# Hybrid layer: chunked gated linear attention and gated short convolution

A Trainium2 kernel in Tile, and a series of changes to it. Each change is traced through the code, then its result is given.

The kernel loads `xT` in eight steps, scales it into `xh` with a remainder `xl`, and takes the gate rank and the first two key projections in the same loop; a `ones` matmul then sums the squares for `rstd`. Weight tiles of `w_t` stream in the order of `TILE_ORDER`, one tile ahead, through four buffers each of `raw`, `whi` and `wlo`, and every projection from these tiles sums three matmul products into one or two of eight PSUM banks. For each of four heads `decay` and `gla_a` to `gla_e` build 64-token chunk decays, scores for pairs of chunks, running states and the normed output, interleaved with projections on TensorE while VectorE, ScalarE and GpSimd do the elementwise work. The convolution branch and the `w_o` product in four column blocks follow, with the post norm and the residual last. Tile inserts the semaphores and hands out slots by tag.

## The reference

~~~python
import jax, jax.numpy as jnp
from jax import lax
import numpy as np
D_MODEL = 2048
BATCH = 1
SEQ = 512
DEPTH = 1
N_META = 16
D_MIX = D_MODEL
GLA_WIDTH = D_MIX // 2
CONV_WIDTH = D_MIX - GLA_WIDTH
GLA_HEADS = 4
GLA_HEAD_V = GLA_WIDTH // GLA_HEADS
GLA_HEAD_K = GLA_HEAD_V // 2
GLA_KEY = GLA_HEADS * GLA_HEAD_K
GATE_RANK = 16
GATE_TAU = 16.0
CHUNK = 64
CONV_K = 3
EPS = 1e-6
PROJ_SIZES = (GLA_KEY, GLA_KEY, GLA_WIDTH, GLA_WIDTH, GATE_RANK,
              CONV_WIDTH, CONV_WIDTH, CONV_WIDTH, CONV_WIDTH)
D_PROJ = sum(PROJ_SIZES)
SPLIT_POINTS = tuple(int(s) for s in np.cumsum(PROJ_SIZES)[:-1])
kernel_name = 'hymba_gla_shortconv_hybrid'
def rmsnorm(x, gain):
    xf = x.astype(jnp.float32)
    y = xf * lax.rsqrt(jnp.mean(xf * xf, axis=-1, keepdims=True) + EPS)
    return (y * gain.astype(jnp.float32)).astype(x.dtype)
def gla_chunked(q, k, v, log_a):
    bsz, L, H, DK = q.shape
    DV = v.shape[-1]
    pad = (-L) % CHUNK
    padf = lambda t: jnp.pad(t, ((0, 0), (pad, 0), (0, 0), (0, 0)))
    q, k, v, log_a = padf(q), padf(k), padf(v), padf(log_a)
    n_chunks = (L + pad) // CHUNK
    rs = lambda t: t.reshape(bsz, n_chunks, CHUNK, H, t.shape[-1])
    q, k, v, log_a = rs(q), rs(k), rs(v), rs(log_a)
    b = jnp.cumsum(log_a, axis=2)
    b_mid = b[:, :, CHUNK // 2 - 1:CHUNK // 2]
    b_last = b[:, :, -1:]
    q_in = q * jnp.exp(b - b_mid)
    k_in = k * jnp.exp(b_mid - b)
    scores = jnp.einsum('bnihd,bnjhd->bnhij', q_in, k_in)
    causal = jnp.tril(jnp.ones((CHUNK, CHUNK), dtype=bool))
    scores = jnp.where(causal, scores, 0.0)
    o_intra = jnp.einsum('bnhij,bnjhe->bnihe', scores, v)
    k_state = k * jnp.exp(b_last - b)
    upd = jnp.einsum('bnchd,bnche->nbhde', k_state, v)
    decay = jnp.exp(b_last[:, :, 0]).transpose(1, 0, 2, 3)
    def step(state, xs):
        u, a = xs
        return a[..., None] * state + u, state
    s0 = jnp.zeros((bsz, H, DK, DV), dtype=q.dtype)
    _, s_prev = lax.scan(step, s0, (upd, decay))
    o_inter = jnp.einsum('bnchd,nbhde->bnche', q * jnp.exp(b), s_prev)
    o = (o_intra + o_inter).reshape(bsz, n_chunks * CHUNK, H, DV)
    return o[:, pad:]
def causal_dwconv(u, w):
    L = u.shape[1]
    up = jnp.pad(u, ((0, 0), (CONV_K - 1, 0), (0, 0)))
    y = w[0] * up[:, 0:L]
    for i in range(1, CONV_K):
        y = y + w[i] * up[:, i:i + L]
    return y
def hybrid_layer(h, g_pre, w_in, w_gate_up, b_gate, g_gla_out, w_conv, w_out, g_post):
    bsz, L, _ = h.shape
    xn = rmsnorm(h, g_pre)
    p = xn @ w_in
    q, k, v, z_gla, r, hc, gate_b, gate_c, z_conv = jnp.split(p, SPLIT_POINTS, axis=-1)
    log_a = jax.nn.log_sigmoid((r @ w_gate_up + b_gate).astype(jnp.float32)) / GATE_TAU
    heads = lambda t, d: t.reshape(bsz, L, GLA_HEADS, d).astype(jnp.float32)
    o = gla_chunked(heads(q, GLA_HEAD_K) * (GLA_HEAD_K ** -0.5), heads(k, GLA_HEAD_K),
                    heads(v, GLA_HEAD_V), log_a.reshape(bsz, L, GLA_HEADS, GLA_HEAD_K))
    o = rmsnorm(o, g_gla_out).reshape(bsz, L, GLA_WIDTH).astype(h.dtype)
    y_gla = o * jax.nn.silu(z_gla)
    y_conv = gate_b * causal_dwconv(gate_c * hc, w_conv) * jax.nn.silu(z_conv)
    y = jnp.concatenate([y_gla, y_conv], axis=-1) @ w_out
    return h + rmsnorm(y, g_post)
def setup_inputs(seed: int = 0) -> dict:
    key = jax.random.key(seed)
    ks = jax.random.split(key, 11)
    f32 = jnp.float32
    x = jax.random.normal(ks[0], (BATCH, SEQ, D_MODEL), f32)
    meta_tokens = jax.random.normal(ks[1], (N_META, D_MODEL), f32)
    norm_pre = 1.0 + 0.02 * jax.random.normal(ks[2], (DEPTH, D_MODEL), f32)
    w_in = jax.random.normal(ks[3], (DEPTH, D_MODEL, D_PROJ), f32) * D_MODEL ** -0.5
    w_gate_up = jax.random.normal(ks[4], (DEPTH, GATE_RANK, GLA_KEY), f32) * GATE_RANK ** -0.5
    b_gate = 0.1 * jax.random.normal(ks[5], (DEPTH, GLA_KEY), f32)
    gla_out_norm = 1.0 + 0.02 * jax.random.normal(ks[6], (DEPTH, GLA_HEAD_V), f32)
    conv_w = jax.random.normal(ks[7], (DEPTH, CONV_K, CONV_WIDTH), f32) * CONV_K ** -0.5
    w_out = jax.random.normal(ks[8], (DEPTH, D_MIX, D_MODEL), f32) * D_MIX ** -0.5
    norm_post = 1.0 + 0.02 * jax.random.normal(ks[9], (DEPTH, D_MODEL), f32)
    return {'x': x, 'meta_tokens': meta_tokens, 'norm_pre': norm_pre, 'w_in': w_in,
            'w_gate_up': w_gate_up, 'b_gate': b_gate, 'gla_out_norm': gla_out_norm,
            'conv_w': conv_w, 'w_out': w_out, 'norm_post': norm_post}
def reference(x, meta_tokens, norm_pre, w_in, w_gate_up, b_gate, gla_out_norm,
              conv_w, w_out, norm_post):
    bsz = x.shape[0]
    meta = jnp.broadcast_to(meta_tokens.astype(x.dtype)[None], (bsz, N_META, D_MODEL))
    h = jnp.concatenate([meta, x], axis=1)
    for layer in range(DEPTH):
        h = hybrid_layer(h, norm_pre[layer], w_in[layer], w_gate_up[layer], b_gate[layer],
                         gla_out_norm[layer], conv_w[layer], w_out[layer], norm_post[layer])
    return h[:, N_META:]
_drawn_inputs = setup_inputs
def setup_inputs(seed=0):
    import zlib
    import numpy as np
    out = dict(_drawn_inputs(seed))
    spreads = {}
    factors = {}
    for name, (base, spread) in spreads.items():
        noise = np.random.default_rng([zlib.crc32(name.encode()), seed]).standard_normal(out[name].shape)
        drawn = base * np.exp(spread * noise) if base else spread * noise
        out[name] = __import__('jax').numpy.asarray(drawn.astype(out[name].dtype))
    for name, factor in factors.items():
        out[name] = (out[name] * factor).astype(out[name].dtype)
    return out
~~~

## The kernel

This version passes the check below.

~~~python
from contextlib import ExitStack
import numpy as np
import concourse.bass as bass
import concourse.tile as tile
from concourse import mybir
from concourse._compat import with_exitstack
F32 = mybir.dt.float32
F32R = F32
U32 = mybir.dt.uint32
AF = mybir.ActivationFunctionType
ALU = mybir.AluOpType
P = 128
D = 2048
KT = D // P
NM = 16
S = 512
L = NM + S
HALF = L // 2
H = 4
DV = 256
RANK = 16
CH = 64
NP = S // P
EPS = 1e-6
TAU = 16.0
U0 = 12
UH = (L - U0) // 2
GRAN = 8 * P
@with_exitstack
def hymba_kernel(ctx, tc, xT, x, g_pre, w_r, w_t, w_up, b_gate, g_gla, w_conv, w_o, g_post, out):
    nc = tc.nc
    PSUM = bass.MemoryType.PSUM
    const = ctx.enter_context(tc.tile_pool(name="const", bufs=1))
    ygp = ctx.enter_context(tc.tile_pool(name="ygp", bufs=1))
    wp = ctx.enter_context(tc.tile_pool(name="wp", bufs=4))
    ps = ctx.enter_context(tc.tile_pool(name="ps", bufs=8, space=PSUM))
    xp_cm = tc.tile_pool(name="xp", bufs=1, side="right")
    xp = xp_cm.__enter__()
    def bank(name):
        return ps.tile([P, 512], F32, tag="bank", name=name)
    gp = const.tile([P, KT], F32, name="gp")
    nc.scalar.dma_start(gp, g_pre)
    wr_raw = const.tile([P, KT, RANK], F32, name="wr_raw")
    nc.scalar.dma_start(wr_raw, w_r)
    wup = const.tile([2 * RANK, H * P], F32, name="wup")
    nc.scalar.dma_start(wup[0:RANK], w_up)
    nc.scalar.dma_start(wup[RANK:2 * RANK], w_up)
    bg = const.tile([P, H], F32, name="bg")
    nc.scalar.dma_start(bg, b_gate)
    gg = const.tile([P, 2], F32, name="gg")
    nc.scalar.dma_start(gg, g_gla)
    wc = const.tile([P, 8, 3], F32, name="wc")
    nc.scalar.dma_start(wc, w_conv)
    ones = const.tile([P, P], F32, name="ones")
    nc.gpsimd.memset(ones, 1.0)
    ident = const.tile([P, P], F32, name="ident")
    nc.gpsimd.memset(ident, 0.0)
    nc.gpsimd.affine_select(out=ident, in_=ident, compare_op=ALU.not_equal, fill=1.0, base=0,
                            pattern=[[-1, P]], channel_multiplier=1)
    mask = const.tile([P, P], F32, name="mask")
    nc.gpsimd.affine_select(out=mask, in_=ones, compare_op=ALU.is_ge, fill=0.0, base=0,
                            pattern=[[1, P]], channel_multiplier=-1)
    nc.gpsimd.memset(mask[0:CH, CH:P], 0.0)
    keep = const.tile([P, L], F32, name="keep")
    nc.gpsimd.memset(keep, 1.0)
    nc.gpsimd.memset(keep[:, 0:1], 0.0)
    nc.gpsimd.memset(keep[:, NM:].rearrange("p (c t) -> p c t", t=CH)[:, :, 0:1], 0.0)
    epst = const.tile([P, 1], F32, name="epst")
    nc.gpsimd.memset(epst, EPS)
    xh = xp.tile([P, KT, L], F32R, name="xh")
    xl = xp.tile([P, KT, L], F32R, name="xl")
    rstd = const.tile([P, L], F32, name="rstd")
    rstd2 = const.tile([P, L], F32, name="rstd2")
    wr2 = const.tile([P, KT, 2 * RANK], F32R, name="wr2")
    nc.scalar.copy(wr2[:, :, 0:RANK], wr_raw)
    nc.vector.tensor_tensor(out=wr2[:, :, RANK:], in0=wr_raw, in1=wr2[:, :, 0:RANK].bitcast(F32),
                            op=ALU.subtract)
    def split(raw, shape, pool=None):
        pool = pool or wp
        hi = pool.tile(shape, F32R, tag="whi", name="whi")
        lo = pool.tile(shape, F32R, tag="wlo", name="wlo")
        nc.scalar.copy(hi, raw)
        nc.vector.tensor_tensor(out=lo, in0=raw, in1=hi.bitcast(F32), op=ALU.subtract)
        return hi, lo
    def load_gran(i, g):
        raw = wp.tile([P, 8, P], F32, tag="raw", name="raw")
        nc.sync.dma_start(raw, w_t[i, :, 8 * g:8 * g + 8, :])
        return split(raw, [P, 8, P])
    def load_tile(i):
        return [load_gran(i, g) for g in range(2)]
    def mm(out_, lhsT, rhs, start, stop):
        nc.tensor.matmul(out_, lhsT, rhs, start=start, stop=stop)
    HALVES = (slice(0, HALF), slice(HALF, L))
    UHALVES = (slice(U0, U0 + UH), slice(U0 + UH, L))
    MAIN = (slice(NM, L),)
    def proj_k(pts, wt, kt, tok):
        hi, lo = wt[kt // 8]
        k = kt % 8
        first, last = kt == 0, kt == KT - 1
        for n, t in enumerate(tok):
            mm(pts[n][:, 0:t.stop - t.start], hi[:, k, :], xh[:, kt, t], first, False)
        for n, t in enumerate(tok):
            mm(pts[n][:, 0:t.stop - t.start], hi[:, k, :], xl[:, kt, t], False, False)
        for n, t in enumerate(tok):
            mm(pts[n][:, 0:t.stop - t.start], lo[:, k, :], xh[:, kt, t], False, last)
    def proj(wt, tok, name):
        pts = [bank(f"{name}_{n}") for n in range(len(tok))]
        for kt in range(KT):
            proj_k(pts, wt, kt, tok)
        return pts
    order = []
    for kind in ("k0", "k1", "q0", "v0", "v1", "q1", "v2", "v3", "k2", "q2", "v4", "v5",
                 "k3", "q3", "v6", "v7"):
        order.append(kind)
    order += [f"z{j}" for j in range(8)]
    for j in range(8):
        order += [f"h{j}", f"c{j}", f"b{j}", f"s{j}"]
    assert order == TILE_ORDER
    loaded = {}
    def want(i):
        if i < len(order) and i not in loaded:
            loaded[i] = load_tile(i)
    nxt = [0]
    def next_proj(name, tok):
        i = nxt[0]
        assert order[i] == name
        nxt[0] += 1
        want(i)
        want(i + 1)
        return proj(loaded.pop(i), tok, name)
    with tc.tile_pool(name="ini", bufs=2, reuse_waits="tile") as ini:
        acc = ini.tile([P, L], F32, name="acc", bufs=1)
        r_ps = [bank("r0"), bank("r1")]
        k_ps = [[bank("k00"), bank("k01")], [bank("k10"), bank("k11")]]
        for c in range(KT // 2):
            xr = ini.tile([P, 2, L], F32, name="xr", bufs=4)
            nc.sync.dma_start(xr, xT[:, 2 * c:2 * c + 2, :])
            if c in (0, 2):
                for i in (0, 1):
                    loaded.setdefault(i, []).append(load_gran(i, c // 2))
            for k in range(2):
                kt = 2 * c + k
                nc.vector.tensor_scalar(out=xh[:, kt, :], in0=xr[:, k, :], scalar1=gp[:, kt:kt + 1],
                                        scalar2=None, op0=ALU.mult)
                nc.vector.scalar_tensor_tensor(out=xl[:, kt, :], in0=xr[:, k, :],
                                               scalar=gp[:, kt:kt + 1],
                                               in1=xh[:, kt, :].bitcast(F32),
                                               op0=ALU.mult, op1=ALU.subtract)
            sq = ini.tile([P, 2, L], F32, name="sq", bufs=2)
            nc.gpsimd.tensor_tensor(out=sq, in0=xr, in1=xr, op=ALU.mult)
            if c == 0:
                nc.vector.tensor_tensor(out=acc, in0=sq[:, 0, :], in1=sq[:, 1, :], op=ALU.add)
            else:
                nc.vector.tensor_tensor(out=acc, in0=acc, in1=sq[:, 0, :], op=ALU.add)
                nc.vector.tensor_tensor(out=acc, in0=acc, in1=sq[:, 1, :], op=ALU.add)
            for k in range(2):
                kt = 2 * c + k
                for n, t in enumerate(HALVES):
                    mm(r_ps[n][0:2 * RANK, 0:HALF], wr2[:, kt, :], xh[:, kt, t], kt == 0, False)
                for n, t in enumerate(HALVES):
                    mm(r_ps[n][0:2 * RANK, 0:HALF], wr2[:, kt, :], xl[:, kt, t], False, kt == KT - 1)
                for j in range(2):
                    proj_k(k_ps[j], loaded[j], kt, HALVES)
        loaded.pop(0), loaded.pop(1)
        nxt[0] = 2
        want(2)
        for n, t in enumerate(HALVES):
            st = bank(f"st{n}")
            mm(st[:, 0:HALF], ones, acc[:, t], True, True)
            nc.scalar.activation(rstd[:, t], st[:, 0:HALF], AF.Sqrt, bias=epst, scale=1.0 / D)
        nc.vector.reciprocal(rstd, rstd)
        nc.vector.tensor_tensor(out=rstd2, in0=rstd, in1=rstd, op=ALU.mult)
    rmain = rstd[:, NM:]
    ygh = ygp.tile([P, 8, S], F32R, name="ygh")
    ygl = ygp.tile([P, 8, S], F32R, name="ygl")
    def split_y(y, yh, yl, j):
        nc.scalar.copy(yh[:, j, :], y)
        nc.gpsimd.tensor_tensor(out=yl[:, j, :], in0=y, in1=yh[:, j, :].bitcast(F32), op=ALU.subtract)
    def chunks(ap):
        return ap.rearrange("p (c t) -> p c t", t=CH)
    with tc.tile_pool(name="gla", bufs=1, reuse_waits="tile") as gla:
        r32 = gla.tile([2 * RANK, L], F32, name="r32")
        for n, t in enumerate(HALVES):
            nc.vector.tensor_tensor(out=r32[:, t], in0=r_ps[n][0:2 * RANK, 0:HALF],
                                    in1=rstd[0:2 * RANK, t], op=ALU.mult)
        kn, qn, vt = {}, {}, {}
        def evac_k(h, pts):
            kn[h] = gla.tile([P, L], F32, tag="kn", name="kn", bufs=2)
            for n, t in enumerate(HALVES):
                nc.vector.tensor_tensor(out=kn[h][:, t], in0=pts[n][:, 0:HALF], in1=rstd[:, t],
                                        op=ALU.mult)
        evac_k(0, k_ps[0])
        evac_k(1, k_ps[1])
        sT = gla.tile([P, NP, P], F32, name="sT")
        nc.gpsimd.memset(sT, 0.0)
        st = {}
        on = gla.tile([P, 8, S], F32, name="on")
        def decay(h):
            B = gla.tile([P, L], F32, name="B")
            a = gla.tile([P, L], F32, name="a")
            for n, t in enumerate(HALVES):
                zp = bank(f"zp{h}{n}")
                mm(zp[:, 0:HALF], wup[:, h * P:(h + 1) * P], r32[:, t], True, True)
                nc.scalar.activation(a[:, t], zp[:, 0:HALF], AF.Abs, bias=bg[:, h:h + 1])
                nc.vector.tensor_scalar(out=B[:, t], in0=zp[:, 0:HALF], scalar1=bg[:, h:h + 1],
                                        scalar2=0.0, op0=ALU.add, op1=ALU.min)
            nc.scalar.activation(a, a, AF.Exp, scale=-1.0)
            nc.scalar.activation(a, a, AF.Ln, bias=1.0)
            nc.gpsimd.tensor_tensor(out=a, in0=B, in1=a, op=ALU.subtract)
            nc.vector.tensor_tensor_scan(out=B, data0=keep, data1=a, initial=0.0,
                                         op0=ALU.mult, op1=ALU.add)
            e_q = gla.tile([P, S], F32, name="e_q")
            e_k = gla.tile([P, S], F32, name="e_k")
            e_s = gla.tile([P, L], F32, name="e_s")
            e_d = gla.tile([P, S], F32, name="e_d")
            dec = gla.tile([P, 8], F32, name="dec")
            Bm = chunks(B[:, NM:])
            nc.vector.tensor_tensor(out=chunks(e_q), in0=Bm,
                                    in1=Bm[:, :, CH // 2 - 1:CH // 2].broadcast_to([P, 8, CH]),
                                    op=ALU.subtract)
            nc.vector.tensor_tensor(out=chunks(e_s[:, NM:]),
                                    in0=Bm[:, :, CH - 1:CH].broadcast_to([P, 8, CH]), in1=Bm,
                                    op=ALU.subtract)
            nc.vector.tensor_tensor(out=e_s[:, 0:NM], in0=B[:, NM - 1:NM].broadcast_to([P, NM]),
                                    in1=B[:, 0:NM], op=ALU.subtract)
            nc.scalar.activation(e_k, e_q, AF.Exp, scale=-1.0 / TAU)
            nc.scalar.activation(e_q, e_q, AF.Exp, scale=1.0 / TAU)
            nc.scalar.activation(e_s, e_s, AF.Exp, scale=1.0 / TAU)
            nc.scalar.activation(e_d, B[:, NM:], AF.Exp, scale=1.0 / TAU)
            nc.scalar.activation(dec, Bm[:, :, CH - 1], AF.Exp, scale=1.0 / TAU)
            st[h] = (e_q, e_k, e_s, e_d, dec)
        def gla_a(h):
            e_q, e_k, e_s, e_d, dec = st[h]
            nc.vector.tensor_tensor(out=e_s, in0=e_s, in1=kn[h], op=ALU.mult)
            nc.gpsimd.tensor_tensor(out=e_k, in0=e_k, in1=kn[h][:, NM:], op=ALU.mult)
            nc.vector.tensor_tensor(out=e_q, in0=e_q, in1=qn[h], op=ALU.mult)
            nc.gpsimd.tensor_tensor(out=e_d, in0=e_d, in1=qn[h], op=ALU.mult)
        def gla_b(h):
            e_q, e_k, e_s, e_d, dec = st[h]
            kt_ = gla.tile([P, NP, P], F32, name="kt_")
            km = gla.tile([NM, P], F32, name="km")
            vk = gla.tile([P, NP, DV], F32, name="vk")
            vm = gla.tile([NM, DV], F32, name="vm")
            tp = bank(f"tpk{h}").rearrange("p (n d) -> p n d", d=P)
            for p in range(NP):
                nc.tensor.transpose(tp[:, p, :], e_s[:, NM + p * P:NM + (p + 1) * P], ident)
            nc.scalar.copy(kt_, tp)
            tm = bank(f"tpm{h}")
            nc.tensor.transpose(tm[0:NM, 0:P], e_s[:, 0:NM], ident)
            for e in range(2):
                nc.tensor.transpose(tm[0:NM, P * (1 + e):P * (2 + e)], vt[h][e][:, 0:NM], ident)
            nc.scalar.copy(km, tm[0:NM, 0:P])
            nc.scalar.copy(vm, tm[0:NM, P:P + DV])
            for e in range(2):
                tv = bank(f"tpv{h}{e}").rearrange("p (n d) -> p n d", d=P)
                for p in range(NP):
                    nc.tensor.transpose(tv[:, p, :], vt[h][e][:, NM + p * P:NM + (p + 1) * P], ident)
                nc.scalar.copy(vk[:, :, e * P:(e + 1) * P], tv)
            sc = bank(f"sc{h}").rearrange("p (n d) -> p n d", d=P)
            for p in range(NP):
                mm(sc[:, p, :], e_k[:, p * P:(p + 1) * P], e_q[:, p * P:(p + 1) * P], True, True)
            nc.vector.copy_predicated(sT, mask.bitcast(U32).unsqueeze(1).broadcast_to([P, NP, P]), sc)
            st[h] = (e_d, dec, kt_, km, vk, vm)
        def gla_c(h):
            e_d, dec, kt_, km, vk, vm = st[h]
            stt = gla.tile([P, 8, DV], F32, name="stt")
            up = {}
            for cs_ in ((0,), (1, 3), (2, 4), (5, 7), (6,)):
                ub = bank(f"up{h}{cs_[0]}").rearrange("p (n d) -> p n d", d=DV)
                for n, c in enumerate(cs_):
                    up[c] = ub[:, n, :]
            for c in range(8):
                if c == 0:
                    mm(up[c], km, vm, True, True)
                else:
                    rows = slice(CH * ((c - 1) % 2), CH * ((c - 1) % 2) + CH)
                    mm(up[c], kt_[rows, (c - 1) // 2, :], vk[rows, (c - 1) // 2, :], True, True)
            nc.vector.tensor_copy(stt[:, 0, :], up[0])
            for c in range(1, 8):
                nc.vector.scalar_tensor_tensor(out=stt[:, c, :], in0=stt[:, c - 1, :],
                                               scalar=dec[:, c - 1:c], in1=up[c],
                                               op0=ALU.mult, op1=ALU.add)
            st[h] = (e_d, vk, stt)
        def gla_d(h):
            e_d, vk, stt = st[h]
            sq = gla.tile([P, 2, S], F32, name="sqo")
            ops = []
            for e in range(2):
                es = slice(e * P, (e + 1) * P)
                op_ = bank(f"o{h}{e}")
                for p in range(NP):
                    mm(op_[:, p * P:(p + 1) * P], vk[:, p, es], sT[:, p, :], True, False)
                    for n in range(2):
                        c = 2 * p + n
                        mm(op_[:, c * CH:(c + 1) * CH], stt[:, c, es], e_d[:, c * CH:(c + 1) * CH],
                           False, n == 1)
                nc.scalar.activation(sq[:, e, :], op_, AF.Square)
                ops.append(op_)
            nc.gpsimd.tensor_tensor(out=sq[:, 0, :], in0=sq[:, 0, :], in1=sq[:, 1, :], op=ALU.add)
            st[h] = (sq, ops)
        def gla_e(h):
            sq, ops = st[h]
            ss = bank(f"ss{h}")
            mm(ss, ones, sq[:, 0, :], True, True)
            rs = sq[:, 1, :]
            nc.scalar.activation(rs, ss, AF.Sqrt, bias=epst, scale=1.0 / DV)
            nc.vector.reciprocal(rs, rs)
            for e in range(2):
                nc.vector.scalar_tensor_tensor(out=on[:, 2 * h + e, :], in0=ops[e],
                                               scalar=gg[:, e:e + 1], in1=rs,
                                               op0=ALU.mult, op1=ALU.mult)
        def do_k(h):
            evac_k(h, next_proj(f"k{h}", HALVES))
        def do_q(h):
            pts = next_proj(f"q{h}", MAIN)
            qn[h] = gla.tile([P, S], F32, name="qn")
            nc.vector.scalar_tensor_tensor(out=qn[h], in0=pts[0], scalar=float(P) ** -0.5, in1=rmain,
                                           op0=ALU.mult, op1=ALU.mult)
        def do_v(h, e):
            pts = next_proj(f"v{2 * h + e}", HALVES)
            t_ = gla.tile([P, L], F32, name=f"vt{e}")
            for n, t in enumerate(HALVES):
                nc.vector.tensor_tensor(out=t_[:, t], in0=pts[n][:, 0:HALF], in1=rstd[:, t],
                                        op=ALU.mult)
            vt.setdefault(h, []).append(t_)
        def do_z(j):
            pts = next_proj(f"z{j}", MAIN)
            z = gla.tile([P, L], F32, tag="kn", name="z", bufs=2)[:, 0:S]
            nc.vector.tensor_tensor(out=z, in0=pts[0], in1=rmain, op=ALU.mult)
            nc.scalar.activation(z, z, AF.Silu)
            return z
        def fin_z(j, z):
            nc.gpsimd.tensor_tensor(out=z, in0=z, in1=on[:, j, :], op=ALU.mult)
            split_y(z, ygh, ygl, j)
        decay(0)
        do_q(0)
        gla_a(0)
        do_v(0, 0)
        do_v(0, 1)
        do_q(1)
        gla_b(0)
        decay(1)
        gla_a(1)
        do_v(1, 0)
        gla_c(0)
        do_v(1, 1)
        gla_d(0)
        do_k(2)
        gla_e(0)
        gla_b(1)
        do_q(2)
        decay(2)
        gla_a(2)
        do_v(2, 0)
        gla_c(1)
        do_v(2, 1)
        gla_d(1)
        do_k(3)
        gla_e(1)
        gla_b(2)
        do_q(3)
        decay(3)
        gla_a(3)
        do_v(3, 0)
        gla_c(2)
        do_v(3, 1)
        gla_d(2)
        z0 = do_z(0)
        gla_e(2)
        gla_b(3)
        fin_z(0, z0)
        z1 = do_z(1)
        gla_c(3)
        fin_z(1, z1)
        z2 = do_z(2)
        gla_d(3)
        fin_z(2, z2)
        z3 = do_z(3)
        gla_e(3)
        fin_z(3, z3)
        for j in range(4, 8):
            fin_z(j, do_z(j))
    ycp = ctx.enter_context(tc.tile_pool(name="ycp", bufs=1, reuse_waits="tile"))
    ych = ycp.tile([P, 8, S], F32R, name="ych")
    ycl = ycp.tile([P, 8, S], F32R, name="ycl")
    W = L - U0
    with tc.tile_pool(name="cv", bufs=2, reuse_waits="tile") as cv:
        for j in range(8):
            hp = next_proj(f"h{j}", UHALVES)
            u = cv.tile([P, W], F32, name="u")
            for n, t in enumerate(UHALVES):
                nc.vector.tensor_tensor(out=u[:, n * UH:(n + 1) * UH], in0=hp[n][:, 0:UH],
                                        in1=rstd2[:, t], op=ALU.mult)
            cp = next_proj(f"c{j}", UHALVES)
            for n in range(2):
                nc.vector.tensor_tensor(out=u[:, n * UH:(n + 1) * UH], in0=cp[n][:, 0:UH],
                                        in1=u[:, n * UH:(n + 1) * UH], op=ALU.mult)
            o0 = NM - U0
            y = cv.tile([P, S], F32, name="y")
            nc.scalar.activation(y, u[:, o0 - 2:o0 - 2 + S], AF.Copy, scale=wc[:, j, 0:1])
            for i in (1, 2):
                nc.vector.scalar_tensor_tensor(out=y, in0=u[:, o0 - 2 + i:o0 - 2 + i + S],
                                               scalar=wc[:, j, i:i + 1], in1=y,
                                               op0=ALU.mult, op1=ALU.add)
            nc.gpsimd.tensor_tensor(out=y, in0=y, in1=rmain, op=ALU.mult)
            bp = next_proj(f"b{j}", MAIN)
            nc.vector.tensor_tensor(out=y, in0=bp[0], in1=y, op=ALU.mult)
            sp = next_proj(f"s{j}", MAIN)
            z = cv.tile([P, S], F32, name="zc")
            nc.vector.tensor_tensor(out=z, in0=sp[0], in1=rmain, op=ALU.mult)
            nc.scalar.activation(z, z, AF.Silu)
            nc.gpsimd.tensor_tensor(out=y, in0=y, in1=z, op=ALU.mult)
            split_y(y, ych, ycl, j)
    xp_cm.__exit__(None, None, None)
    NC = 4
    NW = D // NC
    wq = ctx.enter_context(tc.tile_pool(name="wq", bufs=5, side="right", reuse_waits="tile"))
    op_ = ctx.enter_context(tc.tile_pool(name="op", bufs=1, reuse_waits="tile"))
    gpost = op_.tile([P, D], F32, name="gpost")
    nc.scalar.dma_start(gpost, g_post.partition_broadcast(P))
    yg = op_.tile([P, NP, D], F32, name="yg")
    ssq = op_.tile([P, NP, NC], F32, name="ssq")
    seq = [0]
    def load_out(cc):
        got = []
        for g in range(8):
            raw = wp.tile([P, 2, NW], F32, tag="raw", name="rawo")
            nc.sync.dma_start(raw, w_o[cc, :, 2 * g:2 * g + 2, :])
            got.append(split(raw, [P, 2, NW], wp if seq[0] % 8 < 4 else wq))
            seq[0] += 1
        return got
    for cc in range(NC):
        wt = load_out(cc)
        cs = slice(cc * NW, (cc + 1) * NW)
        for t in range(NP):
            ts_ = slice(t * P, (t + 1) * P)
            pt = bank(f"out{cc}{t}")
            for kt in range(KT):
                hi, lo = wt[kt // 2]
                k = kt % 2
                yh, yl = (ygh, ygl) if kt < 8 else (ych, ycl)
                kk = kt % 8
                mm(pt, yh[:, kk, ts_], hi[:, k, :], kt == 0, False)
                mm(pt, yl[:, kk, ts_], hi[:, k, :], False, False)
                mm(pt, yh[:, kk, ts_], lo[:, k, :], False, kt == KT - 1)
            junk = op_.tile([P, NW], F32, name="junk")
            nc.scalar.activation(junk, pt, AF.Square, accum_out=ssq[:, t, cc:cc + 1])
            nc.vector.tensor_tensor(out=yg[:, t, cs], in0=pt, in1=gpost[:, cs], op=ALU.mult)
            if cc < NC - 1:
                continue
            xt = op_.tile([P, D], F32, name="xt")
            nc.sync.dma_start(xt, x[ts_, :])
            rs = op_.tile([P, 1], F32, name="rs", bufs=2)
            nc.vector.reduce_sum(rs, ssq[:, t, :], axis=mybir.AxisListType.X)
            nc.scalar.activation(rs, rs, AF.Sqrt, bias=epst, scale=1.0 / D)
            nc.vector.reciprocal(rs, rs)
            for q in range(4):
                qs = slice(q * 512, (q + 1) * 512)
                nc.vector.scalar_tensor_tensor(out=yg[:, t, qs], in0=yg[:, t, qs], scalar=rs,
                                               in1=xt[:, qs], op0=ALU.mult, op1=ALU.add)
                nc.sync.dma_start(out[ts_, qs], yg[:, t, qs])
TILE_ORDER = ["k0", "k1", "q0", "v0", "v1", "q1", "v2", "v3", "k2", "q2", "v4", "v5",
              "k3", "q3", "v6", "v7"] + [f"z{j}" for j in range(8)]
for _j in range(8):
    TILE_ORDER += [f"h{_j}", f"c{_j}", f"b{_j}", f"s{_j}"]
_BASE = {"q": 0, "k": 512, "v": 1024, "z": 2048, "h": 3088, "b": 4112, "c": 5136, "s": 6160}
def _layout(inp):
    c = np.ascontiguousarray
    x = np.asarray(inp["x"])[0]
    h = np.concatenate([np.asarray(inp["meta_tokens"]), x], axis=0)
    w_in = np.asarray(inp["w_in"])[0]
    wk = w_in.reshape(KT, P, -1)
    tiles = np.stack([
        wk[:, :, _BASE[n[0]] + P * int(n[1:]):_BASE[n[0]] + P * int(n[1:]) + P].transpose(1, 0, 2)
        for n in TILE_ORDER])
    w_o = np.asarray(inp["w_out"])[0].reshape(KT, P, 4, 512).transpose(2, 1, 0, 3)
    return {
        "xT": c(h.T.reshape(KT, P, L).transpose(1, 0, 2)),
        "x": c(x),
        "g_pre": c(np.asarray(inp["norm_pre"])[0].reshape(KT, P).T),
        "w_r": c(wk[:, :, 3072:3088].transpose(1, 0, 2)),
        "w_t": c(tiles),
        "w_up": c(np.asarray(inp["w_gate_up"])[0]),
        "b_gate": c(np.asarray(inp["b_gate"])[0].reshape(H, P).T),
        "g_gla": c(np.asarray(inp["gla_out_norm"])[0].reshape(2, P).T),
        "w_conv": c(np.asarray(inp["conv_w"])[0].reshape(3, 8, P).transpose(2, 1, 0)),
        "w_o": c(w_o),
        "g_post": c(np.asarray(inp["norm_post"])[0]),
    }
def kernel(**inputs):
    import concourse.bacc as _bacc
    from concourse.bass_utils import run_bass_kernel_spmd as _run
    nc = _bacc.Bacc("TRN2", target_bir_lowering=False, num_devices=1, dynamic_dma_scratch_size=1024)
    arrays, args = {}, []
    for name, a in _layout(inputs).items():
        arrays[f"in_{name}_dram"] = a
        args.append(nc.dram_tensor(f"in_{name}_dram", a.shape, mybir.dt.from_np(a.dtype),
                                   kind="ExternalInput").ap())
    o = nc.dram_tensor("out_0_dram", (S, D), F32, kind="ExternalOutput").ap()
    with tile.TileContext(nc) as tc:
        hymba_kernel(tc, *args, o)
    r = _run(nc, [arrays], core_ids=[0])
    return r.results[0]["out_0_dram"].reshape(1, S, D)
~~~

## The check

Each version is built for the chip and then run in the instruction-level simulator with its race detector on. The run must end, and the outputs must be finite and agree with the reference within bounds. A version can fail by a data race (a PSUM bank conflict among them), a semaphore race, a deadlock, NaN or inf, wrong values, a read of memory that it has not written, or a refusal by the build. The simulator fills memory that was never written with NaN and refuses most reads of bytes that still belong to an earlier tile. Tile gives a tile its slot at its first write; tiles of one tag take their slots in the order in which the code first writes them, while other ready work may be reordered; a deadlock over slots is found when the kernel is built.

## Change 1, to the kernel above

~~~diff
--- before.py
+++ after.py
@@ -5,7 +5,7 @@
 from concourse import mybir
 from concourse._compat import with_exitstack
 F32 = mybir.dt.float32
-F32R = F32
+F32R = mybir.dt.float32r
 U32 = mybir.dt.uint32
 AF = mybir.ActivationFunctionType
 ALU = mybir.AluOpType
@@ -25,7 +25,8 @@
 TAU = 16.0
 U0 = 12
 UH = (L - U0) // 2
-GRAN = 8 * P
+WARM = 9
+XCUT = ((0, 1), (1, 2)) + tuple((k, k + 2) for k in range(2, KT, 2))
 @with_exitstack
 def hymba_kernel(ctx, tc, xT, x, g_pre, w_r, w_t, w_up, b_gate, g_gla, w_conv, w_o, g_post, out):
     nc = tc.nc
@@ -60,7 +61,6 @@
     mask = const.tile([P, P], F32, name="mask")
     nc.gpsimd.affine_select(out=mask, in_=ones, compare_op=ALU.is_ge, fill=0.0, base=0,
                             pattern=[[1, P]], channel_multiplier=-1)
-    nc.gpsimd.memset(mask[0:CH, CH:P], 0.0)
     keep = const.tile([P, L], F32, name="keep")
     nc.gpsimd.memset(keep, 1.0)
     nc.gpsimd.memset(keep[:, 0:1], 0.0)
~~~

The change makes `F32R` a true `float32r`, swaps the constant `GRAN` for `WARM` and `XCUT`, and drops the `memset` of `mask[0:CH, CH:P]`. Two things are to be checked: whether each `matmul` fed by an `F32R` tile has both operands written as `float32r`, and whether `sT` holds only scores within one 64-token chunk when `gla_d` adds the `stt` term.

`hi` and `lo` come from `split`, and `xh`, `xl`, `wr2`, `ygh`, `ygl`, `ych` and `ycl` are also tiles of `F32R`. Each is the `out` of a copy, multiply or subtract, so its producer writes float32r. `proj_k`, the `r_ps` products and the output loop pair such tiles only with each other, so both operands match.

`sT[:, p, :]` is 128 keys by 128 queries, which is chunks 2p and 2p+1. `pattern=[[1, P]]`, `channel_multiplier=-1` and `ALU.is_ge` leave `mask` at 1.0 wherever query ≥ key. All 64 × 64 entries of `mask[0:CH, CH:P]` are therefore 1.0, and `copy_predicated` moves scores of chunk-2p keys with chunk-2p+1 queries into `sT`.

In `gla_d` the product of `vk[:, p, es]` and `sT[:, p, :]` includes these scores. The next matmuls add `stt[:, c, es]` times `e_d`, and `stt[:, c, :]` already contains `up[c]`, built from the keys of chunk c−1. For c = 1, 3, 5 and 7 the preceding chunk is counted twice, so half of the tokens are wrong.

Verdict: it gives wrong values.

Result: the version gave wrong values.

~~~text
output 0 (1, 512, 2048): relative error 3.492e-01 (under 2e-2 is asked for); farthest at (0, 482, 1394): 2.833988666534424 for -1.2167901992797852
~~~

## Change 2, to the kernel above

~~~diff
--- before.py
+++ after.py
@@ -5,7 +5,7 @@
 from concourse import mybir
 from concourse._compat import with_exitstack
 F32 = mybir.dt.float32
-F32R = F32
+F32R = mybir.dt.float32r
 U32 = mybir.dt.uint32
 AF = mybir.ActivationFunctionType
 ALU = mybir.AluOpType
@@ -325,7 +325,7 @@
             vt.setdefault(h, []).append(t_)
         def do_z(j):
             pts = next_proj(f"z{j}", MAIN)
-            z = gla.tile([P, L], F32, tag="kn", name="z", bufs=2)[:, 0:S]
+            z = gla.tile([P, S], F32, name="z", bufs=2)
             nc.vector.tensor_tensor(out=z, in0=pts[0], in1=rmain, op=ALU.mult)
             nc.scalar.activation(z, z, AF.Silu)
             return z
~~~

The change makes `F32R` a true `float32r` and gives `z` in `do_z` its own two-buffer tile of width `S` instead of slots under tag `kn`. Two things are to be checked: whether the `gla` pool with the added slots fits in SBUF beside `const`, `ygp`, `wp` and `xp`, and whether each `matmul` on `F32R` tiles has both operands written as `float32r`.

Per partition, the tiles of `const` take 13,248 bytes, `ygp` 2 × 16,384, `wp` three tags × 4 × 4,096 and `xp` 2 × 33,792. That is 162,752 bytes. The Trainium skill's page "SBUF — State Buffer" gives 224 KiB, or 229,376 bytes, so 66,624 remain even before any DMA scratch.

In `gla`, `r32`, `B`, `a`, `e_s`, `vt0` and `vt1` take 2,112 bytes each, and `kn` keeps two slots of 2,112 for `evac_k`. `sT`, `e_q`, `e_k`, `e_d`, `kt_` and `qn` take 2,048 each, `on` 16,384, `stt` 8,192, `vk` and `sqo` 4,096 each, `vm` 1,024, `km` 512 and `dec` 32. That sums to 63,520. The new tag `z` adds 2 × 2,048, which makes 67,616. This exceeds 66,624, so the pool cannot be placed.

The float32r operands are in order: `hi`, `lo`, `xh`, `xl`, `wr2` and the `y` pairs are each written under `F32R` and multiplied only with each other. The build stops at the `gla` pool.

Verdict: the build refuses it.

Result: the version was refused by the build.

~~~text
ValueError: Not enough space for pool "gla" with 66.03125 kb per partition, max_allocated=0 in MemoryType.SB. There was 63.90625 kb per partition left
  Pool allocated at kernel.py:181
  line 501, in kernel: hymba_kernel(tc, *args, o)
~~~

## Change 3, to the kernel above

~~~diff
--- before.py
+++ after.py
@@ -5,7 +5,7 @@
 from concourse import mybir
 from concourse._compat import with_exitstack
 F32 = mybir.dt.float32
-F32R = F32
+F32R = mybir.dt.float32r
 U32 = mybir.dt.uint32
 AF = mybir.ActivationFunctionType
 ALU = mybir.AluOpType
@@ -185,7 +185,7 @@
                                     in1=rstd[0:2 * RANK, t], op=ALU.mult)
         kn, qn, vt = {}, {}, {}
         def evac_k(h, pts):
-            kn[h] = gla.tile([P, L], F32, tag="kn", name="kn", bufs=2)
+            kn[h] = gla.tile([P, L], F32, name="kn", bufs=2)
             for n, t in enumerate(HALVES):
                 nc.vector.tensor_tensor(out=kn[h][:, t], in0=pts[n][:, 0:HALF], in1=rstd[:, t],
                                         op=ALU.mult)
@@ -264,22 +264,24 @@
         def gla_c(h):
             e_d, dec, kt_, km, vk, vm = st[h]
             stt = gla.tile([P, 8, DV], F32, name="stt")
-            up = {}
-            for cs_ in ((0,), (1, 3), (2, 4), (5, 7), (6,)):
-                ub = bank(f"up{h}{cs_[0]}").rearrange("p (n d) -> p n d", d=DV)
-                for n, c in enumerate(cs_):
-                    up[c] = ub[:, n, :]
-            for c in range(8):
-                if c == 0:
-                    mm(up[c], km, vm, True, True)
-                else:
-                    rows = slice(CH * ((c - 1) % 2), CH * ((c - 1) % 2) + CH)
-                    mm(up[c], kt_[rows, (c - 1) // 2, :], vk[rows, (c - 1) // 2, :], True, True)
-            nc.vector.tensor_copy(stt[:, 0, :], up[0])
-            for c in range(1, 8):
-                nc.vector.scalar_tensor_tensor(out=stt[:, c, :], in0=stt[:, c - 1, :],
-                                               scalar=dec[:, c - 1:c], in1=up[c],
-                                               op0=ALU.mult, op1=ALU.add)
+            for i in range(4):
+                up = bank(f"up{h}{i}").rearrange("p (n d) -> p n d", d=DV)
+                for n in range(2):
+                    c = 2 * i + n
+                    if c == 0:
+                        mm(up[:, n, :], km, vm, True, True)
+                    else:
+                        rows = slice(CH * ((c - 1) % 2), CH * ((c - 1) % 2) + CH)
+                        mm(up[:, n, :], kt_[rows, (c - 1) // 2, :], vk[rows, (c - 1) // 2, :],
+                           True, True)
+                for n in range(2):
+                    c = 2 * i + n
+                    if c == 0:
+                        nc.vector.tensor_copy(stt[:, 0, :], up[:, 0, :])
+                    else:
+                        nc.vector.scalar_tensor_tensor(out=stt[:, c, :], in0=stt[:, c - 1, :],
+                                                       scalar=dec[:, c - 1:c], in1=up[:, n, :],
+                                                       op0=ALU.mult, op1=ALU.add)
             st[h] = (e_d, vk, stt)
         def gla_d(h):
             e_d, vk, stt = st[h]
@@ -325,7 +327,7 @@
             vt.setdefault(h, []).append(t_)
         def do_z(j):
             pts = next_proj(f"z{j}", MAIN)
-            z = gla.tile([P, L], F32, tag="kn", name="z", bufs=2)[:, 0:S]
+            z = gla.tile([P, S], F32, name="z", bufs=2)
             nc.vector.tensor_tensor(out=z, in0=pts[0], in1=rmain, op=ALU.mult)
             nc.scalar.activation(z, z, AF.Silu)
             return z
~~~

The change sets `F32R` to `float32r`, drops the explicit `kn` tag, gives `z` its own two buffers, and regroups `gla_c` into four banks of consecutive chunks. Two things are to be checked: whether matmuls from different row halves of `kt_` and `vk` can share one `up` bank safely, and whether the `gla` pool fits in SBUF with the separate `z` slots.

For c = 2 `rows` is 64:128, and for c = 3 it is 0:64. Both results go to the bank of i = 1, into columns 0:256 and 256:512 of all 128 partitions. Matmuls in different row groups of one tiling mode run concurrently about 4 ns apart, and such row tiles may not write the same 32-partition quadrant of one bank at the same time. This is a collision, and it recurs for i = 2 and 3, but it needs a running program.

Slots are counted earlier, while the program is built. `evac_k` still names its tile `kn`, so that tag keeps two slots of 2,112 bytes. With `r32`, `sT`, `on`, `stt`, `vk`, `sqo`, the `decay` tiles and the rest, `gla` needs 63,520 bytes per partition. The separate `z` tag adds 2 × 2,048, giving 67,616.

The open pools hold 13,248 in `const`, 32,768 in `ygp`, 49,152 in `wp` and 67,584 in `xp`. Of 229,376 bytes, 66,624 are left before DMA scratch. The `gla` pool does not fit, so the build refuses the kernel before any matmul runs.

Verdict: the build refuses it.

Result: the version was refused by the build.

~~~text
ValueError: Not enough space for pool "gla" with 66.03125 kb per partition, max_allocated=0 in MemoryType.SB. There was 63.90625 kb per partition left
  Pool allocated at kernel.py:181
  line 503, in kernel: hymba_kernel(tc, *args, o)
~~~

## Change 4, to the kernel above

~~~diff
--- before.py
+++ after.py
@@ -5,7 +5,7 @@
 from concourse import mybir
 from concourse._compat import with_exitstack
 F32 = mybir.dt.float32
-F32R = F32
+F32R = mybir.dt.float32r
 U32 = mybir.dt.uint32
 AF = mybir.ActivationFunctionType
 ALU = mybir.AluOpType
@@ -64,7 +64,7 @@
     keep = const.tile([P, L], F32, name="keep")
     nc.gpsimd.memset(keep, 1.0)
     nc.gpsimd.memset(keep[:, 0:1], 0.0)
-    nc.gpsimd.memset(keep[:, NM:].rearrange("p (c t) -> p c t", t=CH)[:, :, 0:1], 0.0)
+    nc.gpsimd.memset(keep[:, NM:].rearrange("p (c t) -> p c t", t=P)[:, :, 0:1], 0.0)
     epst = const.tile([P, 1], F32, name="epst")
     nc.gpsimd.memset(epst, EPS)
     xh = xp.tile([P, KT, L], F32R, name="xh")
@@ -82,10 +82,16 @@
         nc.scalar.copy(hi, raw)
         nc.vector.tensor_tensor(out=lo, in0=raw, in1=hi.bitcast(F32), op=ALU.subtract)
         return hi, lo
-    def load_gran(i, g):
+    def load_gran(i, g, cuts=(0, 8)):
         raw = wp.tile([P, 8, P], F32, tag="raw", name="raw")
-        nc.sync.dma_start(raw, w_t[i, :, 8 * g:8 * g + 8, :])
-        return split(raw, [P, 8, P])
+        hi = wp.tile([P, 8, P], F32R, tag="whi", name="whi")
+        lo = wp.tile([P, 8, P], F32R, tag="wlo", name="wlo")
+        for a, b in zip(cuts, cuts[1:]):
+            nc.sync.dma_start(raw[:, a:b, :], w_t[i, :, 8 * g + a:8 * g + b, :])
+            nc.scalar.copy(hi[:, a:b, :], raw[:, a:b, :])
+            nc.vector.tensor_tensor(out=lo[:, a:b, :], in0=raw[:, a:b, :],
+                                    in1=hi[:, a:b, :].bitcast(F32), op=ALU.subtract)
+        return hi, lo
     def load_tile(i):
         return [load_gran(i, g) for g in range(2)]
     def mm(out_, lhsT, rhs, start, stop):
@@ -108,14 +114,7 @@
         for kt in range(KT):
             proj_k(pts, wt, kt, tok)
         return pts
-    order = []
-    for kind in ("k0", "k1", "q0", "v0", "v1", "q1", "v2", "v3", "k2", "q2", "v4", "v5",
-                 "k3", "q3", "v6", "v7"):
-        order.append(kind)
-    order += [f"z{j}" for j in range(8)]
-    for j in range(8):
-        order += [f"h{j}", f"c{j}", f"b{j}", f"s{j}"]
-    assert order == TILE_ORDER
+    order = TILE_ORDER
     loaded = {}
     def want(i):
         if i < len(order) and i not in loaded:
~~~

The change sets `F32R` to `float32r`, spaces the `keep` zeros after the meta tokens by `P`, lets `load_gran` load and split by `cuts`, and takes `order` from `TILE_ORDER`. Two things are to be checked: whether the default `cuts` fill all of `raw`, `hi` and `lo`, and whether `e_d` and `dec`, taken from `B`, cover exactly the 64-token chunks that `gla_c` and `gla_d` use.

With `cuts=(0, 8)`, `zip(cuts, cuts[1:])` yields the single pair (0, 8). The DMA fills `raw[:, 0:8, :]` from `w_t[i, :, 8 * g:8 * g + 8, :]`, and the copy and the subtract cover the same eight rows of `hi` and `lo`. All three tiles are complete, and `order` is the same list as before.

`keep[:, NM:]` has 512 columns. Grouped by `t=P` it gets four zeros, at the starts of chunks 0, 2, 4 and 6. The scan multiplies the running sum by `keep`, so in chunks 1, 3, 5 and 7 `B` still carries the whole sum of the chunk before. `e_q`, `e_k` and `e_s` are differences inside one chunk, so the carried sum cancels there.

`e_d` and `dec` are exponentials of `B` itself. For odd c, `e_d` decays `stt[:, c, :]` by chunk c−1 once more, and `dec[:, c:c + 1]` spans 128 tokens although `stt` advances by 64. At a gate of zero, 64 × −0.69 / 16 is −2.8, a spurious factor of about 0.06. The inter-chunk term is wrong.

Verdict: it gives wrong values.

Result: the version gave wrong values.

~~~text
output 0 (1, 512, 2048): relative error 1.472e-01 (under 2e-2 is asked for); farthest at (0, 321, 1629): -2.250981330871582 for 0.9377429485321045
~~~

## Change 5, to the kernel above

~~~diff
--- before.py
+++ after.py
@@ -5,7 +5,7 @@
 from concourse import mybir
 from concourse._compat import with_exitstack
 F32 = mybir.dt.float32
-F32R = F32
+F32R = mybir.dt.float32r
 U32 = mybir.dt.uint32
 AF = mybir.ActivationFunctionType
 ALU = mybir.AluOpType
~~~

The change sets `F32R` to `float32r`, so the tiles holding the high and low parts of activations and weights take that type. Two things are to be checked: whether every `matmul` reading those tiles has both operands written as `float32r` by their producers, and whether each low part is the remainder against the rounded high part, so the three products in `proj_k` keep the needed accuracy.

`hi` is written by `nc.scalar.copy(hi, raw)` and `lo` by the subtract in `split`, both into `F32R` tiles. `xh` comes from `tensor_scalar`, `xl` from `scalar_tensor_tensor`, `wr2` from a copy and a subtract, and the four `y` tiles from `split_y`. Each writer stores into the float32r tile itself. `proj_k` and the output loop multiply `hi` or `lo` by these tiles, and the `r_ps` products take `wr2` with `xh` or `xl`, so both operands were produced as float32r. The `ones`, score and state matmuls stay F32 on both sides.

Every remainder takes `hi.bitcast(F32)`, `xh[:, kt, :].bitcast(F32)`, `yh[:, j, :].bitcast(F32)` or `wr2[:, :, 0:RANK].bitcast(F32)` as its subtrahend. Those are the stored bits after the float32r write, so the low part holds what that write lost, rounded only by its own float32r write. `proj_k` adds hi·xh, hi·xl and lo·xh, and the output loop does the same. What is left out, the product of two remainders and the rounding of the remainders themselves, is second order in the rounding and far below the 2e-2 bound. Elements stay four bytes, so slots and banks are unchanged.

Verdict: it passes the check.

Result: the version passed the check.

## Change 6, on top of change 5

~~~diff
--- before.py
+++ after.py
@@ -264,22 +264,24 @@
         def gla_c(h):
             e_d, dec, kt_, km, vk, vm = st[h]
             stt = gla.tile([P, 8, DV], F32, name="stt")
-            up = {}
-            for cs_ in ((0,), (1, 3), (2, 4), (5, 7), (6,)):
-                ub = bank(f"up{h}{cs_[0]}").rearrange("p (n d) -> p n d", d=DV)
-                for n, c in enumerate(cs_):
-                    up[c] = ub[:, n, :]
-            for c in range(8):
-                if c == 0:
-                    mm(up[c], km, vm, True, True)
-                else:
-                    rows = slice(CH * ((c - 1) % 2), CH * ((c - 1) % 2) + CH)
-                    mm(up[c], kt_[rows, (c - 1) // 2, :], vk[rows, (c - 1) // 2, :], True, True)
-            nc.vector.tensor_copy(stt[:, 0, :], up[0])
-            for c in range(1, 8):
-                nc.vector.scalar_tensor_tensor(out=stt[:, c, :], in0=stt[:, c - 1, :],
-                                               scalar=dec[:, c - 1:c], in1=up[c],
-                                               op0=ALU.mult, op1=ALU.add)
+            for i in range(4):
+                up = bank(f"up{h}{i}").rearrange("p (n d) -> p n d", d=DV)
+                for n in range(2):
+                    c = 2 * i + n
+                    if c == 0:
+                        mm(up[:, n, :], km, vm, True, True)
+                    else:
+                        rows = slice(CH * ((c - 1) % 2), CH * ((c - 1) % 2) + CH)
+                        mm(up[:, n, :], kt_[rows, (c - 1) // 2, :], vk[rows, (c - 1) // 2, :],
+                           True, True)
+                for n in range(2):
+                    c = 2 * i + n
+                    if c == 0:
+                        nc.vector.tensor_copy(stt[:, 0, :], up[:, 0, :])
+                    else:
+                        nc.vector.scalar_tensor_tensor(out=stt[:, c, :], in0=stt[:, c - 1, :],
+                                                       scalar=dec[:, c - 1:c], in1=up[:, n, :],
+                                                       op0=ALU.mult, op1=ALU.add)
             st[h] = (e_d, vk, stt)
         def gla_d(h):
             e_d, vk, stt = st[h]
~~~

The change regroups the state updates in `gla_c` into four `up` banks of two consecutive chunks, each bank read right after its two matmuls. Two things are to be checked: whether each matmul's `start` leaves the other chunk's finished columns in the bank intact, and whether matmuls reading different row halves of `kt_` and `vk` never write one bank at the same time.

Each chunk's update is one matmul with `start` and `stop` both True. `start` clears the has-written bits of the whole 2 KiB bank but none of its data, and no later matmul accumulates onto these columns. Chunk 2i in columns 0:256 therefore survives the `start` of chunk 2i+1 in columns 256:512.

`rows` begins at `CH * ((c - 1) % 2)`. In bank i = 0, `km` and chunk 1 both start at partition 0. In bank i = 1, chunk 2 reads `kt_` and `vk` at partitions 64:128 and chunk 3 reads them at 0:64. Both write all 128 partitions of that one bank. They stand next to each other in the TensorE queue, with program order alone between them. The Trainium skill's page "TensorE: Matmul & The Clock Gate" has such row tiles running concurrently, about 4 ns apart, and each streams 256 columns.

The Trainium skill's page "PSUM — Partial Sum Buffer" says different row tiles cannot access the same bank at the same time. The two writes overlap in `up` of i = 1 in `gla_c(0)`, and a chip would collide as well.

Verdict: it fails with a data race.

Result: the version failed with a data race.

~~~text
PsumBankConflict: PSUM bank conflict (core 0): PE WRITE(up01_1080) and the earlier PE WRITE(up01_1080) both use PSUM bank 0, partitions 0-31, and nothing orders them: the earlier instruction is PE instruction #668 and engine PE is only synchronized with PE instructions through #563. PSUM collision: two Tensor Engine matmuls from different row tiles (stationary operands at SBUF partitions 64 and 0, tiling mode 64x128) write the same PSUM bank quadrant (partitions 0-127 and 0-127) without ordering. The PE array runs different row tiles of one tiling mode concurrently; on trn2 this is NRT error 1004 (PSUM_COLLISION) at 4 or more fp32 columns per matmul and silently wrong sums at 1-2 columns. Order the two with a semaphore wait, or put them on different banks. (neuron-cc's scheduler fences such pairs, in a pass concourse does not run; Tile serializes the accesses to each PSUM bank.)
[cut]
~~~

## Change 7, to the kernel above

~~~diff
--- before.py
+++ after.py
@@ -60,11 +60,10 @@
     mask = const.tile([P, P], F32, name="mask")
     nc.gpsimd.affine_select(out=mask, in_=ones, compare_op=ALU.is_ge, fill=0.0, base=0,
                             pattern=[[1, P]], channel_multiplier=-1)
-    nc.gpsimd.memset(mask[0:CH, CH:P], 0.0)
     keep = const.tile([P, L], F32, name="keep")
     nc.gpsimd.memset(keep, 1.0)
     nc.gpsimd.memset(keep[:, 0:1], 0.0)
-    nc.gpsimd.memset(keep[:, NM:].rearrange("p (c t) -> p c t", t=CH)[:, :, 0:1], 0.0)
+    nc.gpsimd.memset(keep[:, NM:].rearrange("p (c t) -> p c t", t=P)[:, :, 0:1], 0.0)
     epst = const.tile([P, 1], F32, name="epst")
     nc.gpsimd.memset(epst, EPS)
     xh = xp.tile([P, KT, L], F32R, name="xh")
@@ -82,10 +81,16 @@
         nc.scalar.copy(hi, raw)
         nc.vector.tensor_tensor(out=lo, in0=raw, in1=hi.bitcast(F32), op=ALU.subtract)
         return hi, lo
-    def load_gran(i, g):
+    def load_gran(i, g, cuts=(0, 8)):
         raw = wp.tile([P, 8, P], F32, tag="raw", name="raw")
-        nc.sync.dma_start(raw, w_t[i, :, 8 * g:8 * g + 8, :])
-        return split(raw, [P, 8, P])
+        hi = wp.tile([P, 8, P], F32R, tag="whi", name="whi")
+        lo = wp.tile([P, 8, P], F32R, tag="wlo", name="wlo")
+        for a, b in zip(cuts, cuts[1:]):
+            nc.sync.dma_start(raw[:, a:b, :], w_t[i, :, 8 * g + a:8 * g + b, :])
+            nc.scalar.copy(hi[:, a:b, :], raw[:, a:b, :])
+            nc.vector.tensor_tensor(out=lo[:, a:b, :], in0=raw[:, a:b, :],
+                                    in1=hi[:, a:b, :].bitcast(F32), op=ALU.subtract)
+        return hi, lo
     def load_tile(i):
         return [load_gran(i, g) for g in range(2)]
     def mm(out_, lhsT, rhs, start, stop):
~~~

The change drops the `memset` of `mask[0:CH, CH:P]`, spaces the `keep` zeros after the meta tokens by `P`, and lets `load_gran` load and split by `cuts`. Two things are to be checked: whether the default `cuts` fill all of `raw`, `hi` and `lo`, and whether `sT`, `e_d` and `dec` agree on one chunk length with the midpoints in `decay` and the states in `gla_c`.

`cuts=(0, 8)` gives one pass of the loop with a = 0 and b = 8. The DMA, the copy and the subtract each cover `[:, 0:8, :]`, which is all of `raw`, `hi` and `lo`, so the weights are whole.

`stt` advances by 64 tokens: `up[c]` adds the keys of chunk c−1, and `gla_d` gives `stt[:, c, es]` to the queries of chunk c. `mask[0:CH, CH:P]` now stays 1.0 from `affine_select`, so `sT` also pairs chunk-2p keys with chunk-2p+1 queries. Those keys reach odd chunks twice, through `sT` and through `stt`.

After the meta tokens `keep` is zero only at the starts of chunks 0, 2, 4 and 6, so `B` spans 128 tokens. This does not reconcile the two. `e_q` and `e_k` subtract separate 64-token midpoints, which leaves each cross score too large by the exponential of the midpoint difference over `TAU`. For odd c, `e_d` and `dec` also decay chunk c−1 a second time. Both faults land in the same sums of `gla_d`, and queries in chunks 1 to 7 come out wrong.

Verdict: it gives wrong values.

Result: the version gave wrong values.

~~~text
output 0 (1, 512, 2048): relative error 3.473e-01 (under 2e-2 is asked for); farthest at (0, 482, 1394): 2.81809663772583 for -1.2167901992797852
~~~
